# A change to a kernel

A Trainium2 kernel in raw Bass. Each change is traced through the code before it is run; then its result is given, and at the end why.

## The inputs

From the reference program:

~~~python
D_MODEL = 1024
BATCH = 1
SEQ = 256
DEPTH = 1
MIX_WIDTH = D_MODEL
POOL_WIDTH = MIX_WIDTH // 2
POOL_WINDOWS = (2, 4, 8, 16)
N_POOL_GROUPS = len(POOL_WINDOWS)
POOL_GROUP_WIDTH = POOL_WIDTH // N_POOL_GROUPS
ATTN_WIDTH = MIX_WIDTH - POOL_WIDTH
HEAD_DIM = 64
N_HEADS = ATTN_WIDTH // HEAD_DIM
IN_WIDTH = POOL_WIDTH + 3 * ATTN_WIDTH + N_HEADS
D_FF = 4 * D_MODEL
BLOCK_Q = 128
LN_EPS = 1e-5
NEG_INF = -1e30
ALPHA = float((2.0 * DEPTH) ** 0.25)
BETA = float((8.0 * DEPTH) ** -0.25)
DEPTH_2 = 2
N_MIXERS = 4
EPS = 1e-6
D_FF_2 = 2816
REL_BUCKETS = 32
REL_MAX_DIST = 2048
REL_HEADS = 8
A_HEADS = 8
A_HEAD_DIM = D_MODEL // A_HEADS
IDX_HEADS = 8
IDX_DIM = 64
TOPK_MAX = 256
Q_BLOCK = 128
A_SPLITS = (D_MODEL, 2 * D_MODEL, 3 * D_MODEL,
            3 * D_MODEL + IDX_HEADS * IDX_DIM,
            3 * D_MODEL + IDX_HEADS * IDX_DIM + IDX_DIM)
A_IN = 3 * D_MODEL + IDX_HEADS * IDX_DIM + IDX_DIM + IDX_HEADS
B_CHUNK = 128
B_HALF = 3 * D_MODEL
B_GROUPS = 8
def setup_inputs(seed=0):
    out = dict(first_inputs(seed))
    for name, value in second_inputs(seed + 1).items():
        if name != "x":
            out[name + "_2"] = value
    return out
def setup_inputs(seed=0):
    import zlib
    import numpy as np
    out = dict(_drawn_inputs(seed))
    spreads = {}
    factors = {'b_b_in_2': 3.995, 'b_ln_g_2': 3.398, 'b_ln_b_2': 8.0, 'b_b_sp_2': 3.303}
    for name, (base, spread) in spreads.items():
        noise = np.random.default_rng([zlib.crc32(name.encode()), seed]).standard_normal(out[name].shape)
        drawn = base * np.exp(spread * noise) if base else spread * noise
        out[name] = __import__('jax').numpy.asarray(drawn.astype(out[name].dtype))
    for name, factor in factors.items():
        out[name] = (out[name] * factor).astype(out[name].dtype)
    return out
~~~

## The kernel

This version passes the check below. Parts that the changes do not touch are left out, as marked.

~~~python
from collections import namedtuple
from contextlib import ExitStack
import numpy as np
import concourse.bass as bass
from concourse import mybir
F32 = mybir.dt.float32
F32R = mybir.dt.float32r
ACT = mybir.ActivationFunctionType
ALU = mybir.AluOpType
AX_X = mybir.AxisListType.X
P = 128
SEQ = 256
TT = SEQ // P
D = 1024
KD = D // P
N = 512
SLAB = 2048
RAW = 3
RING = 6
VW = 1024
VRING = 3
WIDTH = 512
HEADS = 8
DH1, DH2 = 64, 128
DI = 64
DFF1, DFF2, HALF_B = 4096, 2816, 3072
GROUP_B = HALF_B // 8
TOPK = 64
# ... lines 29 to 32 left out
BUCKETS, MAX_DIST = 32, 2048
DISTS = 384
# ... lines 35 to 38 left out
def column_slabs(w, cols):
    part = w[:, cols].reshape(2, 4, P, N)
# ... lines 41 to 43 left out
def wide_slab(w):
    out = np.zeros((KD, P, 256), w.dtype)
    out[:, :, :w.shape[1]] = w.reshape(KD, P, -1)
    return out.transpose(1, 0, 2).reshape(1, P, SLAB)
# ... lines 48 to 55 left out
class Splits:
    def __init__(self, one, total):
        self.next, self.one, self.total = 0, one, total
    def upto(self, end):
        while self.next < min(end, self.total):
            self.one(self.next)
            self.next += 1
def spread(ap, dims):
    return bass.AP(tensor=ap.tensor, offset=ap.offset, ap=[ap.ap[0]] + dims)
# ... lines 65 to 76 left out
def build(nc, dr):
    with ExitStack() as ctx:
        def sb(name, shape, dt=F32):
            return ctx.enter_context(nc.sbuf_tensor(name, shape, dt))
        def also(name, shape, words):
            return nc.alloc_sbuf_tensor_at(name, shape, F32, offset=nc.sbuf_base - 4 * words)
        def sem(name):
            return ctx.enter_context(nc.semaphore(name))
        def stage(name, signals, first=0, count=0):
            return namedtuple(name, "first end " + signals)(
                first, first + count, *[sem(f"{name}_{s}") for s in signals.split()])
# ... lines 88 to 94 left out
        hl = sb("hl", [P, 2, 2, N], F32R)
# ... lines 96 to 98 left out
        reg = sb("reg", [P, 7168])
        idr = sb("idr", [P, P], F32R)
        idf = sb("idf", [P, P])
        causal = sb("causal", [P, P])
        st = sb("st", [P, 192])
        acc = ctx.enter_context(nc.psum_tensor("acc", [P, 4, N], F32))
        mm = ctx.enter_context(nc.psum_tensor("mm", [P, 2, N], F32))
        tp = ctx.enter_context(nc.psum_tensor("tp", [P, 2, N], F32))
        SQ, RSTD, VAR, MV, BN, WI, BSP, PSC, BF, LRSTD = 0, 2, 4, 6, 10, 82, 98, 106, 110, 166
        CQ, MX, NEG, RS, REC, HALF, TOP = 112, 128, 132, 140, 148, 152, 156
        U1, V1, QT1, KT1, CF, NCF, GZ, GE = 0, 1024, 2048, 3072, 4096, 4352, 4608, 4864
        POOLW, BUCK, TABLE, REL, ONES = 5120, 5632, 6016, 6400, 6656
        QT2, KT2, V2, KI, SCORE, SEL = 0, 2048, 4096, 6144, 6400, 6656
        VB, WSP = 0, 6144
        raw_loaded = [sem(f"raw_loaded{i}") for i in range(RAW)]
        vec_loaded = [sem(f"vec_loaded{i}") for i in range(VRING)]
        hi_done, lo_done, slab_used = sem("hi_done"), sem("lo_done"), sem("slab_used")
        const_loaded, half_set, idr_ready = sem("const_loaded"), sem("half_set"), sem("idr_ready")
        small_loaded, bands_loaded, h_loaded = sem("small_loaded"), sem("bands_loaded"), sem("h_loaded")
        x_loaded, x_hi, x_lo = [sem("x_loaded0"), sem("x_loaded1")], sem("x_hi"), sem("x_lo")
        table_ready, table_copied = sem("table_ready"), sem("table_copied")
        table_stored, tables_stored = sem("table_stored"), sem("tables_stored")
        bias_loaded, wsp_loaded, wsp_masked = sem("bias_loaded"), sem("wsp_loaded"), sem("wsp_masked")
        vector_step, stored = sem("vector_step"), sem("stored")
        LAYER = "var_ready eps_added rstd_ready"
        FUSED = "unit_ready gate_ready hid_ready hl_hi hl_ready tp_ready ht_ready acc_ready"
        PROJ = "unit_ready evac"
        ATT = ("sc_ready bias_ready p_ready tp_ready pt_ready pv_ready att_ready "
# ... lines 127 to 130 left out
        def norm_stage(i, split_to=0):
            return Norm(TT * max(i - 1, 0), 2 * TT * i, split_to, *norm_sems)
        at = [0]
        def slabs(n):
# ... lines 135 to 141 stand in the diff
        l0 = stage("l0", LAYER)
        mlp = stage("mlp", FUSED, **slabs(4 * (DFF1 // 512)))
        l1 = stage("l1", LAYER)
        ffa = stage("ffa", FUSED, **slabs(3 * (DFF2 // 256)))
        a_in = stage("a_in", PROJ, **slabs(15))
        idx = stage("idx", "rel_ready relu_ready rel_used sel_ready")
        att2 = stage("att2", ATT)
        a_out = stage("a_out", "acc_ready", **slabs(4))
# ... lines 150 to 155 left out
        SLABS = at[0]
# ... lines 157 to 159 left out
        n0, n1, n2, n3, n4, n5, n6, n7 = (norm_stage(i, end) for i, end in enumerate(
            (f_mlp.start, f_ffa.start, ffa.end + RING, f_ffb.start, f_ffc.start, ffc.end + RING,
             f_ffd.start, 0)))
        def unit_list(stg, parts):
            out, m, ready = [], stg.first, 0
            for kind, dest, step, factor in parts:
                for i in range(1 if kind == "wide" else 2):
                    last = kind == "wide" or i == 1
                    ready += not last
                    out.append(Unit(
                        kind=kind, m=m, i=i, last=last, to=dest + i * step, factor=factor,
                        wait=(slab_used, m + (1 if kind == "wide" else 2)) if last
                        else (stg.unit_ready, ready)))
# ... lines 173 to 190 stand in the diff
        def half_of(head):
            return 64 * (head % 4 // 2), (2 * (head // 4) + head % 2) * SEQ
# ... lines 193 to 196 left out
        def key_blocks(g):
            return sum(t + 1 for t, _ in GROUPS[:g])
        def xn_tile(t):
            return hid[:, :] if t == 0 else hlf[:, 1, :]
        def acc_done(eng, src, t):
            if t == 0:
                eng.wait_ge(src.acc_ready, 1)
            else:
                eng.wait_ge(slab_used, src.end)
        def unit_done(eng, stg, f, c, t, i):
            if t == 0:
                eng.wait_ge(stg.unit_ready, c + 1 + i * f.period)
            else:
                eng.wait_ge(slab_used, f.up[c] + 2 + i * f.slabs)
# ... lines 211 to 324 left out
        def _(act):
# ... lines 326 to 330 left out
            splits = Splits(hi, SLABS)
# ... lines 332 to 350 left out
            def fused(stg, f, gate, width):
# ... lines 352 to 357 left out
                def turned(c, t, i):
                    for j in range(f.rows):
                        g = f.rows * (2 * c + t) + j
                        act.wait_ge(stg.tp_ready, g + 1 + i * 2 * f.rows * f.period)
                        nc.scalar.activation(ht[:, t, :, 2 * j:2 * j + 2, :],
                                             tp[:, g % 2, :].rearrange("p (i q n) -> p i q n", i=2, q=2),
                                             ACT.Copy).then_inc(stg.ht_ready, 1)
# ... lines 365 to 386 left out
            def silu_gate(stg, f, n):
                def gate(c, t, i):
                    unit_done(act, stg, f, c, t, i)
                    if c == 0:
                        act.wait_ge(n.rstd_ready, n.tiles + t + 1)
# ... lines 392 to 400 left out
                  .then_inc(mlp.gate_ready, 1)
            def gelu_gate(c, t, i):
# ... lines 403 to 409 stand in the diff
                        act.wait_ge(a.tp_ready, key_blocks(g))
                    keys = P * (GROUPS[g][0] + 1)
                    s = scores_of(g)
                    for i in range(4):
                        r = 4 * (g % 2) + i
                        ins = nc.scalar.activation(
                            hid[:, place_of(g) + i * keys:place_of(g) + (i + 1) * keys],
                            s[:, i, :], ACT.Exp, bias=st[:, NEG + r:NEG + r + 1],
                            accum_out=st[:, RS + r:RS + r + 1])
                    ins.then_inc(a.p_ready, 1)
                def turned(g):
                    if g >= 2:
                        act.wait_ge(a.pv_ready, g)
                    for kb in range(GROUPS[g][0] + 1):
                        n = key_blocks(g) + kb
                        act.wait_ge(a.tp_ready, n + 1)
                        nc.scalar.activation(ptf[:, place_of(g) + kb * N:place_of(g) + (kb + 1) * N],
                                             tp[:, n % 2, :], ACT.Copy).then_inc(a.pt_ready, 1)
                def to_xt(t):
                    for j in range(tiles // 4):
                        tp_to_xt(a.xtp_ready, tiles // 4 * t + j, base + 4 * j, t, a.hi_ready)
                exps(0)
                exps(1)
                between()
                turned(0)
# ... lines 435 to 440 stand in the diff
                to_xt(1)
            for j in range(2):
                act.dma_start(hlf[:, j, :], dr["x_turned"][:, j, :]).then_inc(x_loaded[j], 16)
            for j in range(2):
                act.wait_ge(x_loaded[j], 16)
                nc.scalar.activation(xt[:, 0, 4 * j:4 * j + 4, :].rearrange("p k n -> p (k n)"),
                                     hlf[:, j, :], ACT.Copy).then_inc(x_hi, 1)
                splits.upto(j + 1)
# ... lines 449 to 456 stand in the diff
                    act.wait_ge(gates.abs_ready, 1)
# ... lines 458 to 471 stand in the diff
            fused(ffa, f_ffa, silu_gate(ffa, f_ffa, n1), 256)
            norm(n2, first=True)
            def relus(g):
# ... lines 475 to 477 left out
                keys = 4 * P * (GROUPS[g][0] + 1)
                nc.scalar.activation(by_head(hlf[:, g % 2, 0:keys]), scores_of(g), ACT.Relu, scale=DI ** -0.5)\
                  .then_inc(idx.relu_ready, 1)
            for n, u in enumerate(A_UNITS):
# ... lines 482 to 489 stand in the diff
            fused(ffc, f_ffc, silu_gate(ffc, f_ffc, n4), 256)
            norm(n5)
            for n, u in enumerate(B_UNITS):
                splits.upto(u.m + RING)
                v = reg[:, u.to:u.to + N]
                act.wait_ge(b_in.evac, n + 1)
# ... lines 496 to 502 left out
        def _(dve):
            steps = [0]
            def step(ins):
                steps[0] += 1
                ins.then_inc(vector_step, 1)
                dve.wait_ge(vector_step, steps[0])
            def lo(m, f=None, i=0):
                dve.wait_ge(hi_done, m + 1 + (i * f.slabs if f else 0))
                nc.vector.tensor_tensor(wlo[:, m % RING, :], raw[:, m % RAW, :], whi[:, m % RING, :],
                                        ALU.subtract).then_inc(lo_done, 1)
            splits = Splits(lo, SLABS)
            def half(t, j):
# ... lines 515 to 523 left out
            def layer(l, src, t, v, after=None):
# ... lines 525 to 539 left out
                for j in range(2):
                    ins = nc.vector.scalar_tensor_tensor(
# ... lines 542 to 556 left out
            def add_acc(n, src, t, factor, v=None):
# ... lines 558 to 560 left out
                for j in range(2):
                    ins = nc.vector.scalar_tensor_tensor(half(t, j), acc[:, 2 * t + j, :], factor, half(t, j),
# ... lines 563 to 619 left out
            def mixed_unit(c, t, i):
# ... lines 621 to 634 left out
                for g, a, b in mix_pieces(c):
                    y = hid[:, t * N + a:t * N + b]
                    ins = nc.vector.scalar_tensor_tensor(y, mm[:, 1, a:b], st[:, BSP + g:BSP + g + 1], y,
# ... lines 638 to 641 left out
            def normalize_v(c, t):
# ... lines 643 to 647 left out
                step(nc.vector.scalar_tensor_tensor(x, x, st[:, MV + 2 * t:MV + 2 * t + 1],
                                                    vec_of(v, N, (c % 2) * N), ALU.subtract, ALU.mult))
# ... lines 650 to 656 stand in the diff
                    s = scores_of(g)
                    post(g, s)
                    if g >= 2:
                        dve.wait_ge(a.p_ready, g - 1)
                    mx, neg = st[:, MX:MX + 4], st[:, NEG + 4 * (g % 2):NEG + 4 * (g % 2) + 4]
                    step(nc.vector.tensor_reduce(mx, s, AX_X, ALU.max))
                    if a is att1:
                        cq = st[:, CQ + 8 * t + 4 * hh:CQ + 8 * t + 4 * hh + 4]
                        step(nc.vector.tensor_tensor(mx, mx, cq, ALU.add))
                        nc.vector.tensor_tensor(neg, cq, mx, ALU.subtract).then_inc(a.bias_ready, 1)
                    else:
                        nc.vector.tensor_scalar(neg, mx, -1.0, None, ALU.mult).then_inc(a.bias_ready, 1)
                def scaled(g):
                    dve.wait_ge(a.pv_ready, g + 1)
                    r = RS + 4 * (g % 2)
                    step(nc.vector.reciprocal(st[:, REC:REC + 4], st[:, r:r + 4]))
                    if g == 2:
                        dve.wait_ge(a.xtp_ready, tiles // 4)
                    hh = GROUPS[g][1]
                    nc.vector.tensor_tensor(by_head(att[:, hh * 4 * width:(hh + 1) * 4 * width]),
# ... lines 677 to 680 left out
                def turned(t):
                    for j in range(tiles // 4):
                        tp_to_xt(a.hi_ready, tiles // 4 * t + j, base + 4 * j, t, a.xt_ready)
# ... lines 684 to 694 stand in the diff
            def evacuate(stg, n, u):
                dve.wait_ge(*u.wait)
                if u.kind == "wide" and stg is w_in:
                    nc.vector.tensor_scalar(reg[0:HEADS, GZ:GZ + SEQ], mm[0:HEADS, n % 2, 0:SEQ],
                                            st[0:HEADS, BF:BF + 1], None, ALU.add).then_inc(gates.z_ready, 1)
                    return
                if u.kind == "wide":
                    nc.vector.tensor_copy(reg[:, KI:KI + SEQ], mm[:, n % 2, 0:SEQ])
                    nc.vector.tensor_scalar(st[:, WI:WI + 16], mm[:, n % 2, SEQ:SEQ + 16],
                                            HEADS ** -0.5, None, ALU.mult).then_inc(stg.evac, 1)
                    return
                to = hid[:, u.i * N:(u.i + 1) * N] if u.to < N and u.kind == "turned" and u is not None \
                    and stg is a_in and u.m == A_UNITS[QI_UNIT].m else reg[:, u.to:u.to + N]
                if u.factor is None:
                    ins = nc.vector.tensor_copy(to, mm[:, n % 2, :])
                else:
                    ins = nc.vector.tensor_scalar(to, mm[:, n % 2, :], u.factor, None, ALU.mult)
                ins.then_inc(stg.evac, 1)
            for j in range(2):
                k = slice(4 * j, 4 * j + 4)
                dve.wait_ge(x_hi, j + 1)
                nc.vector.tensor_tensor(xt[:, 1, k, :].rearrange("p k n -> p (k n)"), hlf[:, j, :],
                                        xt[:, 0, k, :].rearrange("p k n -> p (k n)"), ALU.subtract)\
                  .then_inc(x_lo, 1)
# ... lines 719 to 725 stand in the diff
                    z, e = reg[0:HEADS, GZ:GZ + SEQ], reg[0:HEADS, GE:GE + SEQ]
                    cf = reg[0:HEADS, CF:CF + SEQ]
                    dve.wait_ge(gates.ln_ready, 1)
                    step(nc.vector.scalar_tensor_tensor(z, z, 0.0, e, ALU.min, ALU.subtract))
                    step(nc.vector.tensor_tensor_scan(cf, reg[0:HEADS, ONES:ONES + SEQ], z, 0.0,
# ... lines 731 to 747 stand in the diff
                for p in range(2):
                    dve.wait_ge(pool.y_ready, p + 1)
# ... lines 750 to 754 left out
                          .then_inc(pool.y_scaled, 1)
                dve.wait_ge(pool.hi_ready, 1)
# ... lines 757 to 765 stand in the diff
                to_xt(n0, t)
            fused(mlp, f_mlp, squared_unit, N)
            for t in range(TT):
                layer(l1, mlp, t, 2).then_inc(n1.sum_ready, 1)
                dve.wait_ge(n1.sum_ready, n1.tiles + t + 1)
# ... lines 771 to 775 left out
            norm(n2, ffa, 0.5, 5, first=True)
# ... lines 777 to 783 stand in the diff
                    w = WI + 8 * t + 4 * hh + i
                    if hh == 0 and i == 0:
                        step(nc.vector.tensor_scalar(score, rel, st[:, w:w + 1], 0.0, ALU.mult, ALU.add))
                    elif i < 3:
                        step(nc.vector.scalar_tensor_tensor(score, rel, st[:, w:w + 1], score,
                                                            ALU.mult, ALU.add))
                    else:
# ... lines 791 to 812 stand in the diff
                keys = P * (t + 1)
                bias = htf[:, :].rearrange("p (i n) -> p i n", i=HEADS)[:, 4 * hh:4 * hh + 4, SEQ - keys:SEQ]
# ... lines 815 to 822 stand in the diff
            fused(ffc, f_ffc, gated_unit(ffc, f_ffc), 256)
# ... lines 824 to 829 left out
            for n, u in enumerate(B_UNITS):
# ... lines 831 to 833 left out
                if n < 2:
                    dve.wait_ge(n5.rstd_ready, n5.tiles + n + 1)
                nc.vector.scalar_tensor_tensor(reg[:, u.to:u.to + N], mm[:, n % 2, :],
                                               st[:, RSTD + u.i:RSTD + u.i + 1],
                                               vec_of(9 + n // 4, N, (n // 2 % 2) * N), ALU.mult, ALU.add)\
                  .then_inc(b_in.evac, 1)
# ... lines 840 to 853 left out
        def _(pe):
            def product(out, a, b, first, last):
                nc.tensor.matmul(out, a[0], b[0], start=first, stop=False)
                nc.tensor.matmul(out, a[0], b[1], start=False, stop=False)
                return nc.tensor.matmul(out, a[1], b[0], start=False, stop=last)
            def x_tile(k, t):
                return [xt[:, i, k, t * P:(t + 1) * P] for i in range(2)]
# ... lines 861 to 864 left out
            def row(m, k, half):
                return [w[:, m % RING, k * D + half * N:k * D + (half + 1) * N] for w in (whi, wlo)]
            def wide(m, k, start, n):
# ... lines 868 to 879 left out
            def project(stg, n, u, between=None):
                if n >= 2:
                    if stg is not w_in or n - 2 < GATE_UNIT:
                        pe.wait_ge(stg.evac, n - 1)
                    elif n - 2 == GATE_UNIT:
                        pe.wait_ge(gates.z_ready, 1)
                    else:
                        pe.wait_ge(stg.evac, n - 2)
                if u.kind == "tokens":
                    token_unit(n % 2, u.m, u.i, u.last, stg.unit_ready, between=between)
                elif u.kind == "turned":
                    for j in range(2):
                        for k in range(KD):
                            if k % 4 == 0:
                                pe.wait_ge(lo_done, u.m + k // 4 + 1)
# ... lines 895 to 897 left out
                            if u.last and j == 1 and k % 4 == 3:
                                ins.then_inc(slab_used, 1)
                    if not u.last:
                        ins.then_inc(stg.unit_ready, 1)
                else:
                    pe.wait_ge(lo_done, u.m + 1)
                    for k in range(KD):
                        ins = product(mm[:, n % 2, 0:SEQ], wide(u.m, k, 0, P), x_all(k), k == 0, k == KD - 1)
                    if stg is a_in:
                        for t in range(TT):
                            for k in range(KD):
# ... lines 909 to 931 stand in the diff
                    g = 2 * t + j
                    pe.wait_ge(n.xn_ready, n.halves + g + 1)
                    if g >= 2:
                        pe.wait_ge(n.xt_ready, n.halves + g - 1)
                    for k in range(4):
                        ins = nc.tensor.transpose(tp[:, g % 2, k * P:(k + 1) * P],
                                                  src[:, (4 * j + k) * P:(4 * j + k + 1) * P], idf[:, :])
                    ins.then_inc(n.tp_ready, 1)
            def fused(stg, f, norm, following=None, source=None, spatial=None, at=4):
# ... lines 941 to 987 left out
                if norm is not None:
                    if at == KD:
                        turn_tile()
                    pe.wait_ge(norm.xt_ready, norm.halves + 4)
# ... lines 992 to 1005 left out
                down(last, 0, 0)
# ... lines 1007 to 1024 stand in the diff
                        n = key_blocks(g) + kb
                        if n >= 2:
                            pe.wait_ge(a.pt_ready, n - 1)
                        for i in range(4):
                            p = place_of(g) + (i * (t + 1) + kb) * P
# ... lines 1030 to 1036 stand in the diff
                        for kb in range(t + 1):
                            p = place_of(g) + kb * N + i * P
                            ins = nc.tensor.matmul(mm[:, g % 2, i * width:(i + 1) * width], ptf[:, p:p + P],
                                                   value(kb, 4 * hh + i), start=kb == 0, stop=kb == t)
                    ins.then_inc(a.pv_ready, 1)
                def turn_att(t):
                    pe.wait_ge(a.att_ready, 2 * t + 2)
                    for j in range(tiles // 4):
                        g = tiles // 4 * t + j
                        if g >= 2:
                            pe.wait_ge(a.xt_ready, g - 1)
                        for k in range(4):
                            ins = nc.tensor.transpose(tp[:, g % 2, k * P:(k + 1) * P],
                                                      att[:, (4 * j + k) * P:(4 * j + k + 1) * P], idf[:, :])
                        ins.then_inc(a.xtp_ready, 1)
# ... lines 1052 to 1069 stand in the diff
                             reg[0:BUCKETS, BUCK:BUCK + DISTS], start=True, stop=True).then_inc(table_ready, 1)
            pe.wait_ge(gates.cf_ready, 1)
            pe.wait_ge(const_loaded, 32)
            for t in range(TT):
# ... lines 1074 to 1088 stand in the diff
                    return nc.tensor.matmul(out, reg[:, U1 + t * N + g * P:U1 + t * N + (g + 1) * P],
                                            band[:, b:b + P], start=first, stop=last)
# ... lines 1091 to 1097 left out
                for p in range(2):
                    pe.wait_ge(pool.d_copied, p + 1)
                    for q in range(2):
                        g = 2 * p + q
                        ins = nc.tensor.matmul(mm[:, p, q * SEQ:(q + 1) * SEQ],
                                               reg[:, POOLW + g * P:POOLW + (g + 1) * P],
                                               htf[:, g * SEQ:(g + 1) * SEQ], start=True, stop=True)
# ... lines 1105 to 1113 stand in the diff
            pe.wait_ge(n1.xt_ready, n1.halves + 2)
            fused(ffa, f_ffa, n1, at=KD)
            turn_norm(n2, 0)
            pe.wait_ge(n2.xt_ready, n2.halves + 2)
            def index_scores(g):
                t, hh = GROUPS[g]
                if g == 0:
                    pe.wait_ge(a_in.evac, QI_UNIT + 1)
                if g >= 2:
                    pe.wait_ge(idx.relu_ready, g - 1)
                keys = P * (t + 1)
                for i in range(4):
                    head = 4 * hh + i
                    r, c = half_of(head)
                    ins = nc.tensor.matmul(scores_of(g)[:, i, :],
# ... lines 1129 to 1149 stand in the diff
            fused(ffc, f_ffc, n4, lambda: turn_norm(n5, 0))
            pe.wait_ge(n5.xt_ready, n5.halves + 2)
            for n, u in enumerate(B_UNITS):
                project(b_in, n, u, (4, lambda: turn_norm(n5, 1)) if n == 0 else None)
                if n == 0:
                    pe.wait_ge(n5.xt_ready, n5.halves + 4)
            pe.wait_ge(b_in.evac, len(B_UNITS))
# ... lines 1157 to 1167 left out
            pe.wait_ge(n6.xt_ready, n6.halves + 2)
            fused(ffd, f_ffd, n6)
def mix_pieces(c):
    out, at = [], c * N
    while at < (c + 1) * N:
        g = at // GROUP_B
        end = min((g + 1) * GROUP_B, (c + 1) * N)
# ... lines 1175 to 1187 left out
def bucket_rows():
    d = np.maximum(SEQ - 1 - np.arange(DISTS), 0)
    half = BUCKETS // 2
# ... lines 1191 to 1193 left out
def kernel(**inputs):
# ... lines 1195 to 1197 left out
    x, w_in, w_mix = a["x"][0], a["w_in"][0], a["a_w_in_2"][0]
    q = WIDTH
    fout = 4 * WIDTH
    gate = np.zeros((D, P), w_in.dtype)
    gate[:, :HEADS] = w_in[:, fout:fout + HEADS]
    qi, ki = 3 * D, 3 * D + HEADS * DI
    key = w_mix[:, ki:ki + DI]
    index = np.concatenate([key, key, w_mix[:, ki + DI:ki + DI + HEADS]], 1)
# ... lines 1206 to 1210 left out
    def cols(w, start):
        return column_slabs(w, np.r_[start:start + N])
    def paired(w, start):
# ... lines 1214 to 1225 stand in the diff
           ffn(1, 1)])
    g2 = a["norm_g_2"]
# ... lines 1228 to 1231 left out
    for j in range(3):
        part = slice(j * D, (j + 1) * D)
# ... lines 1234 to 1262 left out
~~~

## The check

Each version is built for the chip and then run in the instruction-level simulator with its race detector on. The run must end, and the outputs must be finite and agree with the reference within bounds. A version can fail by a data race, a semaphore race, a deadlock, NaN or inf, wrong values, a read of memory that it has not written, or a refusal by the build. The simulator fills memory that was never written with NaN and refuses most reads of bytes that still belong to an earlier tile. The race detector takes semaphore waits and drains, with what follows from them, as order. Queue order serves between TensorE's matmuls and transposes, except in the row-tile case below; on another engine it does not order a compute instruction's write after an earlier compute instruction's read, whatever the distance. It also counts as data races, when nothing orders them, two engines on one PSUM bank and 32-partition quadrant, reads included; two matmuls from different row tiles of one tiling mode into one bank and quadrant; and two Pool instructions in which different Q7 cores both read or both write the same 16 partitions, the cores being counted from each operand's start partition. A wait on an engine's compute instruction covers its earlier compute instructions. Most reads of SBUF or PSUM bytes last written under another tensor's name are refused, padding included.

## Change 1, to the kernel above

~~~diff
--- before.py
+++ after.py
@@ -135,7 +135,7 @@
             at[0] += n
             return dict(first=at[0] - n, count=n)
         w_in = stage("w_in", PROJ, **slabs(9))
-        gates = stage("gates", "z_ready abs_ready exp_ready ln_ready cf_ready cq_ready cq_copied")
+        gates = stage("gates", "z_ready abs_ready exp_ready ln_ready cf_ready nc_hi nc_ready cq_ready")
         pool = stage("pool", "d_ready d_copied y_ready y_scaled hi_ready xt_ready")
         att1 = stage("att1", ATT)
         w_out = stage("w_out", "acc_ready", **slabs(4))
@@ -173,18 +173,20 @@
                 m += 1 if kind == "wide" else 2
             assert m == stg.end
             return out
-        IN_UNITS = unit_list(w_in, [("tokens", U1, N, None), ("wide", 0, 0, None), ("tokens", V1, N, None),
-                                    ("turned", QT1, N, DH1 ** -0.5), ("turned", KT1, N, None)])
+        IN_UNITS = unit_list(w_in, [("tokens", V1, N, None), ("wide", 0, 0, None), ("turned", QT1, N, DH1 ** -0.5),
+                                    ("turned", KT1, N, None), ("tokens", U1, N, None)])
         A_UNITS = unit_list(a_in, [("tokens", V2, D, None), ("wide", 0, 0, None), ("turned", -1, N, None),
-                                   ("tokens", V2 + N, D, None),
                                    ("turned", QT2, N, None), ("turned", QT2 + D, N, None),
-                                   ("turned", KT2, N, None), ("turned", KT2 + D, N, None)])
+                                   ("turned", KT2, N, None), ("turned", KT2 + D, N, None),
+                                   ("tokens", V2 + N, D, None)])
         B_UNITS = unit_list(b_in, [("tokens", VB + c * N, HALF_B, None) for c in range(HALF_B // N)])
         GATE_UNIT = 2
         QI_UNIT = 4
-        INDEX_AFTER = {6: 0, 8: 1, 10: 2, 12: 3}
+        INDEX_AFTER = {4: 0, 5: 1, 8: 2, 9: 3}
+        SELECT_AFTER = {6: (0, 0), 7: (0, 1), 10: (1, 0), 11: (1, 1)}
         GROUPS = [(t, hh) for t in range(TT) for hh in range(2)]
         ptf, att = hlf[:, 0, :], hlf[:, 1, :]
+        nc_hi, nc_lo = hl[0:HEADS, 1, 1, 0:SEQ], hl[0:HEADS, 1, 1, SEQ:2 * SEQ]
         def scores_of(g):
             pair = acc[:, 2 * (g % 2):2 * (g % 2) + 2, :].rearrange("p b (i n) -> p (b i) n", i=2)
             return pair[:, :, 0:P * (GROUPS[g][0] + 1)]
@@ -403,7 +405,7 @@
                 act.wait_ge(mixb.unit_taken, 2 * c + t + 1 + i * 2 * f_mix.period)
                 nc.scalar.activation(hid[:, t * N:(t + 1) * N], hid[:, t * N:(t + 1) * N],
                                      ACT.Gelu_apprx_tanh).then_inc(mixb.gate_ready, 1)
-            def attention(a, tiles, base, between):
+            def attention(a, tiles, base, end, between):
                 def exps(g):
                     act.wait_ge(a.bias_ready, g + 1)
                     if g >= 2:
@@ -435,6 +437,7 @@
                 turned(1)
                 exps(2)
                 to_xt(0)
+                splits.upto(end)
                 turned(2)
                 exps(3)
                 turned(3)
@@ -449,8 +452,8 @@
             splits.upto(4)
             act.wait_ge(const_loaded, 32)
             nc.scalar.activation(idr[:, :], idf[:, :], ACT.Copy).then_inc(idr_ready, 1)
-            for u in IN_UNITS:
-                if u is IN_UNITS[GATE_UNIT + 2]:
+            for n, u in enumerate(IN_UNITS):
+                if n == GATE_UNIT + 2:
                     z, e = reg[0:HEADS, GZ:GZ + SEQ], reg[0:HEADS, GE:GE + SEQ]
                     act.wait_ge(gates.z_ready, 1)
                     nc.scalar.activation(e, z, ACT.Abs).then_inc(gates.abs_ready, 1)
@@ -458,14 +461,15 @@
                     nc.scalar.activation(e, e, ACT.Exp, scale=-1.0).then_inc(gates.exp_ready, 1)
                     act.wait_ge(gates.exp_ready, 1)
                     nc.scalar.activation(e, e, ACT.Ln, bias=1.0).then_inc(gates.ln_ready, 1)
+                if n == GATE_UNIT + 4:
+                    act.wait_ge(gates.cf_ready, 1)
+                    nc.scalar.activation(nc_hi, reg[0:HEADS, NCF:NCF + SEQ], ACT.Copy).then_inc(gates.nc_hi, 1)
                 splits.upto(u.m + RING)
             def pooled():
                 act.wait_ge(pool.y_scaled, 4)
                 nc.scalar.activation(xt[:, 0, 0:4, :].rearrange("p k n -> p (k n)"), htf[:, 1024:2048],
                                      ACT.Copy).then_inc(pool.hi_ready, 1)
-                splits.upto(w_in.end + RING)
-            attention(att1, WIDTH // P, WIDTH // P, pooled)
-            splits.upto(w_out.first + RING)
+            attention(att1, WIDTH // P, WIDTH // P, w_in.end + RING, pooled)
             norm(n0, squares=False)
             fused(mlp, f_mlp, relu_gate, N)
             norm(n1)
@@ -482,8 +486,7 @@
                 splits.upto(u.m + RING)
                 if n in INDEX_AFTER:
                     relus(INDEX_AFTER[n])
-            attention(att2, D // P, 0, lambda: splits.upto(a_in.end + RING))
-            splits.upto(a_out.first + RING)
+            attention(att2, D // P, 0, a_in.end + RING, lambda: None)
             norm(n3)
             fused(ffb, f_ffb, silu_gate(ffb, f_ffb, n3), 256)
             norm(n4)
@@ -650,7 +653,7 @@
                 nc.vector.scalar_tensor_tensor(x, x, st[:, LRSTD + t:LRSTD + t + 1],
                                                vec_of(v + 1, N, (c % 2) * N), ALU.mult, ALU.add)\
                   .then_inc(vln.done, 1)
-            def attention(a, width, tiles, base, post, between):
+            def attention(a, width, tiles, base, end, post, between):
                 def maxima(g):
                     t, hh = GROUPS[g]
                     dve.wait_ge(a.sc_ready, g + 1)
@@ -684,11 +687,13 @@
                 maxima(0)
                 maxima(1)
                 between()
+                maxima(2)
                 scaled(0)
-                maxima(2)
                 scaled(1)
+                splits.upto(end - 1)
+                turned(0)
                 maxima(3)
-                turned(0)
+                splits.upto(end)
                 scaled(2)
                 scaled(3)
                 turned(1)
@@ -719,7 +724,7 @@
                 splits.upto(j + 1)
             step(nc.vector.memset(reg[0:HEADS, ONES:ONES + SEQ], 1.0))
             dve.wait_ge(small_loaded, 6 * 16)
-            for n, u in enumerate(IN_UNITS):
+            for n, u in enumerate(IN_UNITS[:-1]):
                 splits.upto(u.m + RING)
                 evacuate(w_in, n, u)
                 if n == GATE_UNIT + 3:
@@ -731,17 +736,22 @@
                                                       ALU.mult, ALU.add))
                     nc.vector.tensor_scalar(reg[0:HEADS, NCF:NCF + SEQ], cf, -1.0, None, ALU.mult)\
                       .then_inc(gates.cf_ready, 1)
-            dve.wait_ge(table_ready, 1)
-            nc.vector.tensor_copy(reg[0:HEADS, TABLE:TABLE + DISTS], tp[0:HEADS, 1, 0:DISTS])\
-              .then_inc(table_copied, 1)
-            dve.wait_ge(gates.cq_ready, 1)
-            step(nc.vector.tensor_copy(st[:, CQ:CQ + 16], tp[:, 0, 0:16]))
+                    dve.wait_ge(gates.nc_hi, 1)
+                    nc.vector.tensor_tensor(nc_lo, reg[0:HEADS, NCF:NCF + SEQ], nc_hi, ALU.subtract)\
+                      .then_inc(gates.nc_ready, 1)
+                if n == len(IN_UNITS) - 2:
+                    dve.wait_ge(table_ready, 1)
+                    nc.vector.tensor_copy(reg[0:HEADS, TABLE:TABLE + DISTS], tp[0:HEADS, 1, 0:DISTS])\
+                      .then_inc(table_copied, 1)
+                    dve.wait_ge(gates.cq_ready, 1)
+                    step(nc.vector.tensor_copy(st[:, CQ:CQ + 16], tp[:, 0, 0:16]))
             dve.wait_ge(const_loaded, 32)
             def mask_diagonal(g, s):
                 keys = P * (GROUPS[g][0] + 1)
                 d = s[:, :, keys - P:keys]
                 step(nc.vector.tensor_tensor(d, d, spread(causal[:, :], [[0, 4], [1, P]]), ALU.add))
             def pooled():
+                evacuate(w_in, len(IN_UNITS) - 1, IN_UNITS[-1])
                 for p in range(2):
                     dve.wait_ge(pool.d_ready, p + 1)
                     nc.vector.tensor_copy(htf[:, p * N:(p + 1) * N], mm[:, p, :]).then_inc(pool.d_copied, 1)
@@ -757,9 +767,7 @@
                 nc.vector.tensor_tensor(xt[:, 1, 0:4, :].rearrange("p k n -> p (k n)"), htf[:, D:2 * D],
                                         xt[:, 0, 0:4, :].rearrange("p k n -> p (k n)"), ALU.subtract)\
                   .then_inc(pool.xt_ready, 1)
-                splits.upto(w_in.end + RING)
-            attention(att1, DH1, WIDTH // P, WIDTH // P, mask_diagonal, pooled)
-            splits.upto(w_out.first + RING)
+            attention(att1, DH1, WIDTH // P, WIDTH // P, w_in.end + RING, mask_diagonal, pooled)
             dve.wait_ge(h_loaded, 16 * TT)
             for t in range(TT):
                 layer(l0, w_out, t, 0, lambda j, ins: ins.then_inc(n0.xn_ready, 1))
@@ -777,7 +785,7 @@
             def index(g):
                 t, hh = GROUPS[g]
                 keys = P * (t + 1)
-                score, sel = reg[:, SCORE:SCORE + keys], reg[:, SEL + t * SEQ:SEL + t * SEQ + keys]
+                score = reg[:, SCORE:SCORE + keys]
                 dve.wait_ge(idx.relu_ready, g + 1)
                 for i in range(4):
                     rel = hlf[:, g % 2, i * keys:(i + 1) * keys]
@@ -791,22 +799,28 @@
                         nc.vector.scalar_tensor_tensor(score, rel, st[:, w:w + 1], score, ALU.mult, ALU.add)\
                           .then_inc(idx.rel_used, 1)
                         dve.wait_ge(idx.rel_used, g + 1)
-                if hh == 0:
-                    return
-                diagonal = reg[:, SCORE + keys - P:SCORE + keys]
-                step(nc.vector.tensor_tensor(diagonal, diagonal, causal[:, :], ALU.add))
-                for r in range(TOPK // 8):
+            def select(t, part):
+                keys = P * (t + 1)
+                score, sel = reg[:, SCORE:SCORE + keys], reg[:, SEL + t * SEQ:SEL + t * SEQ + keys]
+                if part == 0:
+                    diagonal = reg[:, SCORE + keys - P:SCORE + keys]
+                    step(nc.vector.tensor_tensor(diagonal, diagonal, causal[:, :], ALU.add))
+                for r in range(TOPK // 16):
                     step(nc.vector.max(out=st[:, TOP:TOP + 8], in_=score))
                     step(nc.vector.match_replace(out=score, in_to_replace=st[:, TOP:TOP + 8],
                                                  in_values=score, imm_value=TAKEN))
+                if part == 0:
+                    return
                 step(nc.vector.tensor_scalar(sel, score, TAKEN / 2, MASKED, ALU.is_gt, ALU.mult))
                 diagonal = reg[:, SEL + t * SEQ + keys - P:SEL + t * SEQ + keys]
                 step(nc.vector.tensor_tensor(diagonal, diagonal, causal[:, :], ALU.add))
-            for n, u in enumerate(A_UNITS):
+            for n, u in enumerate(A_UNITS[:-1]):
                 splits.upto(u.m + RING)
                 evacuate(a_in, n, u)
                 if n in INDEX_AFTER:
                     index(INDEX_AFTER[n])
+                if n in SELECT_AFTER:
+                    select(*SELECT_AFTER[n])
             dve.wait_ge(bias_loaded, 16)
             def bias_and_select(g, s):
                 t, hh = GROUPS[g]
@@ -815,8 +829,8 @@
                 step(nc.vector.scalar_tensor_tensor(s, s, DH2 ** -0.5, bias, ALU.mult, ALU.add))
                 sel = reg[:, SEL + t * SEQ:SEL + t * SEQ + keys]
                 step(nc.vector.tensor_tensor(s, s, spread(sel, [[0, 4], [1, keys]]), ALU.add))
-            attention(att2, DH2, D // P, 0, bias_and_select, lambda: splits.upto(a_in.end + RING))
-            splits.upto(a_out.first + RING)
+            attention(att2, DH2, D // P, 0, a_in.end + RING, bias_and_select,
+                      lambda: evacuate(a_in, len(A_UNITS) - 1, A_UNITS[-1]))
             norm(n3, a_out, 1.0, 6)
             fused(ffb, f_ffb, gated_unit(ffb, f_ffb), 256)
             norm(n4, ffb, 0.5, 7)
@@ -909,23 +923,19 @@
                                 ins = product(mm[:, n % 2, SEQ + 8 * t:SEQ + 8 * t + 8], x_tile(k, t),
                                               wide(u.m, k, P, 8), k == 0, k == KD - 1)
                     ins.then_inc(slab_used, 1)
-            def out_slabs(stg, following=None):
+            def out_slab(stg, t, j):
                 n = stg.end - stg.first
-                for t in range(TT):
-                    for j in range(n):
-                        m = stg.first + j
-                        if t == 0:
-                            pe.wait_ge(lo_done, m + 1)
-                        elif j == n - 1 and following is not None:
-                            following()
-                        for k in range(2):
-                            for half in range(2):
-                                ins = product(acc[:, 2 * t + half, :], x_tile(2 * j + k, t), row(m, k, half),
-                                              j == 0 and k == 0, j == n - 1 and k == 1)
-                        if t == 1:
-                            ins.then_inc(slab_used, 1)
-                        elif j == n - 1:
-                            ins.then_inc(stg.acc_ready, 1)
+                m = stg.first + j
+                if t == 0:
+                    pe.wait_ge(lo_done, m + 1)
+                for k in range(2):
+                    for half in range(2):
+                        ins = product(acc[:, 2 * t + half, :], x_tile(2 * j + k, t), row(m, k, half),
+                                      j == 0 and k == 0, j == n - 1 and k == 1)
+                if t == 1:
+                    ins.then_inc(slab_used, 1)
+                elif j == n - 1:
+                    ins.then_inc(stg.acc_ready, 1)
             def turn_norm(n, t, src=None):
                 src = xn_tile(t) if src is None else src
                 for j in range(2):
@@ -1007,18 +1017,18 @@
                 down(last - 1, 1, 0)
                 turn(last, 1, 0)
                 down(last, 1, 0)
-            def attention(a, score, value, width, between):
+            def attention(a, score, value, width, out, between, following):
                 tiles = HEADS * width // P
-                def scores(g):
+                def scores(g, turn_after=None):
                     t, hh = GROUPS[g]
                     if g >= 2:
                         pe.wait_ge(a.p_ready, g - 1)
-                    keys = P * (t + 1)
-                    s = scores_of(g)
                     for i in range(4):
-                        ins = score(s[:, i, :], t, 4 * hh + i, keys)
+                        if i == turn_after:
+                            turn_att(0)
+                        ins = score(scores_of(g)[:, i, :], t, 4 * hh + i, P * (t + 1))
                     ins.then_inc(a.sc_ready, 1)
-                def values(g):
+                def turn_probs(g):
                     t, hh = GROUPS[g]
                     pe.wait_ge(a.p_ready, g + 1)
                     for kb in range(t + 1):
@@ -1030,7 +1040,9 @@
                             ins = nc.tensor.transpose(tp[:, n % 2, i * P:(i + 1) * P], hid[:, p:p + P],
                                                       idf[:, :])
                         ins.then_inc(a.tp_ready, 1)
-                    pe.wait_ge(a.pt_ready, key_blocks(g + 1) if g < 3 else 6)
+                def values(g):
+                    t, hh = GROUPS[g]
+                    pe.wait_ge(a.pt_ready, key_blocks(g) + t + 1)
                     if g >= 2:
                         pe.wait_ge(a.att_ready, g - 1)
                     for i in range(4):
@@ -1052,18 +1064,35 @@
                 scores(0)
                 scores(1)
                 between()
+                turn_probs(0)
+                turn_probs(1)
+                scores(2)
                 values(0)
-                scores(2)
                 values(1)
-                scores(3)
-                turn_att(0)
+                scores(3, turn_after=2)
+                if a is att1:
+                    pe.wait_ge(pool.xt_ready, 1)
                 pe.wait_ge(a.xt_ready, tiles // 4)
+                turn_probs(2)
+                out_slab(out, 0, 0)
                 values(2)
+                turn_probs(3)
+                out_slab(out, 0, 1)
                 values(3)
+                out_slab(out, 0, 2)
+                out_slab(out, 0, 3)
                 turn_att(1)
-                pe.wait_ge(a.xt_ready, tiles // 2)
+                if a is att2:
+                    pe.wait_ge(a.xt_ready, tiles // 2)
+                out_slab(out, 1, 0)
+                out_slab(out, 1, 1)
+                if a is att1:
+                    pe.wait_ge(a.xt_ready, tiles // 2)
+                out_slab(out, 1, 2)
+                following()
+                out_slab(out, 1, 3)
             pe.wait_ge(x_lo, 1)
-            for n, u in enumerate(IN_UNITS):
+            for n, u in enumerate(IN_UNITS[:-1]):
                 project(w_in, n, u, (4, lambda: pe.wait_ge(x_lo, 2)) if n == 0 else None)
             pe.wait_ge(small_loaded, 6 * 16)
             nc.tensor.matmul(tp[0:HEADS, 1, 0:DISTS], reg[0:BUCKETS, REL:REL + HEADS],
@@ -1074,15 +1103,20 @@
                 ins = nc.tensor.transpose(tp[:, 0, 8 * t:8 * t + 8], reg[0:HEADS, CF + t * P:CF + (t + 1) * P],
                                           idf[0:HEADS, 0:HEADS])
             ins.then_inc(gates.cq_ready, 1)
-            pe.wait_ge(w_in.evac, len(IN_UNITS) - 1)
+            pe.wait_ge(w_in.evac, len(IN_UNITS) - 3)
+            pe.wait_ge(gates.nc_ready, 1)
+            pe.wait_ge(idr_ready, 1)
             def score1(out, t, head, keys):
                 r, c = half_of(head)
                 nc.tensor.matmul(out, reg[r:r + 64, QT1 + c + t * P:QT1 + c + (t + 1) * P],
                                  reg[r:r + 64, KT1 + c:KT1 + c + keys], start=True, stop=False)
-                return nc.tensor.matmul(out, spread(idf[0:HEADS, head:head + 1], [[0, P]]),
-                                        reg[0:HEADS, NCF:NCF + keys], start=False, stop=True)
+                pick = spread(idr[0:HEADS, head:head + 1], [[0, P]])
+                nc.tensor.matmul(out, pick, nc_hi[:, 0:keys], start=False, stop=False)
+                return nc.tensor.matmul(out, pick, nc_lo[:, 0:keys], start=False, stop=True)
             def pooled():
+                project(w_in, len(IN_UNITS) - 1, IN_UNITS[-1])
                 pe.wait_ge(bands_loaded, 16)
+                pe.wait_ge(w_in.evac, len(IN_UNITS) - 1)
                 band = h[:, :, :].rearrange("p t d -> p (t d)")
                 def banded(out, t, kind, g, first, last):
                     b = (4 * kind + g) * P
@@ -1105,9 +1139,8 @@
                     ins.then_inc(pool.y_ready, 1)
                 pe.wait_ge(pool.y_scaled, 4)
             attention(att1, score1, lambda kb, head: reg[:, V1 + kb * N + head * DH1:
-                                                         V1 + kb * N + (head + 1) * DH1], DH1, pooled)
-            pe.wait_ge(pool.xt_ready, 1)
-            out_slabs(w_out, lambda: turn_norm(n0, 0, h[:, 0, :]))
+                                                         V1 + kb * N + (head + 1) * DH1],
+                      DH1, w_out, pooled, lambda: turn_norm(n0, 0, h[:, 0, :]))
             pe.wait_ge(n0.xt_ready, n0.halves + 2)
             pe.wait_ge(idr_ready, 1)
             fused(mlp, f_mlp, n0, lambda: turn_norm(n1, 0), h[:, 1, :], at=KD)
@@ -1129,21 +1162,24 @@
                                            hid[r:r + 64, c + t * P:c + (t + 1) * P],
                                            reg[r:r + 64, KI:KI + keys], start=True, stop=True)
                 ins.then_inc(idx.rel_ready, 1)
-            for n, u in enumerate(A_UNITS):
+            for n, u in enumerate(A_UNITS[:-1]):
                 project(a_in, n, u, (6, lambda: turn_norm(n2, 1)) if n == 0 else None)
                 if n == 0:
                     pe.wait_ge(n2.xt_ready, n2.halves + 4)
                 if n in INDEX_AFTER:
                     index_scores(INDEX_AFTER[n])
-            pe.wait_ge(a_in.evac, len(A_UNITS))
+            pe.wait_ge(a_in.evac, len(A_UNITS) - 2)
             pe.wait_ge(idx.relu_ready, 4)
             def score2(out, t, head, keys):
                 c = head * SEQ
                 return nc.tensor.matmul(out, reg[:, QT2 + c + t * P:QT2 + c + (t + 1) * P],
                                         reg[:, KT2 + c:KT2 + c + keys], start=True, stop=True)
+            def last_unit():
+                project(a_in, len(A_UNITS) - 1, A_UNITS[-1])
+                pe.wait_ge(a_in.evac, len(A_UNITS))
             attention(att2, score2, lambda kb, head: reg[:, V2 + kb * D + head * DH2:
-                                                         V2 + kb * D + (head + 1) * DH2], DH2, lambda: None)
-            out_slabs(a_out, lambda: turn_norm(n3, 0))
+                                                         V2 + kb * D + (head + 1) * DH2],
+                      DH2, a_out, last_unit, lambda: turn_norm(n3, 0))
             pe.wait_ge(n3.xt_ready, n3.halves + 2)
             fused(ffb, f_ffb, n3, lambda: turn_norm(n4, 0))
             pe.wait_ge(n4.xt_ready, n4.halves + 2)
@@ -1214,12 +1250,12 @@
         heads = start + np.arange(HEADS * 64).reshape(2, 2, 2, 64)
         return column_slabs(w, heads.transpose(0, 2, 1, 3).reshape(-1))
     slabs = np.concatenate(
-        [cols(w_in, 0), wide_slab(gate), cols(w_in, 3 * q), paired(w_in, q), paired(w_in, 2 * q),
+        [cols(w_in, 3 * q), wide_slab(gate), paired(w_in, q), paired(w_in, 2 * q), cols(w_in, 0),
          row_slabs(a["w_out"][0]),
          fused_slabs(a["w_mlp1"][0], a["w_mlp2"][0], 512, DFF1 // 512, lambda c: np.r_[512 * c:512 * c + 512]),
          ffn(0, 0),
-         cols(w_mix, 2 * D), wide_slab(index), paired(w_mix, qi), cols(w_mix, 2 * D + N),
-         cols(w_mix, 0), cols(w_mix, N), cols(w_mix, D), cols(w_mix, D + N),
+         cols(w_mix, 2 * D), wide_slab(index), paired(w_mix, qi),
+         cols(w_mix, 0), cols(w_mix, N), cols(w_mix, D), cols(w_mix, D + N), cols(w_mix, 2 * D + N),
          row_slabs(a["a_w_out_2"][0]), ffn(0, 1), ffn(1, 0)]
         + [cols(b_in, HALF_B + N * c) for c in range(HALF_B // N)]
         + [fused_slabs(b_in, a["b_w_out_2"][0], 512, HALF_B // 512, lambda c: np.r_[512 * c:512 * c + 512]),
~~~

### Trace

1. The hunks in order:
 - gates: `cq_copied` is dropped; `nc_hi` and `nc_ready` are added.
 - Unit lists: w_in becomes V1, wide, QT1, KT1, U1; a_in moves `V2 + N` last. `INDEX_AFTER` changes, `SELECT_AFTER` is new, and `nc_hi`, `nc_lo` are slices of `hl`, partitions 0-7.
 - ACT attention takes `end` and splits after `to_xt(0)`; the input loop writes `nc_hi`; later splits are dropped.
 - DVE attention: `maxima(2)` moves ahead of `scaled(0)`, and `splits.upto(end - 1)` and `turned(0)` ahead of `maxima(3)`; `st` columns MX, NEG, RS and REC are involved.
 - DVE w_in loop drops its last unit, which `pooled` now evacuates; it writes `nc_lo`.
 - `index` is split into `index` and `select`, on `reg` SCORE and SEL.
 - PE: `out_slabs` becomes `out_slab`; `values` is split from `turn_probs`; output slabs are interleaved into attention; `score1` uses `idr`, `nc_hi`, `nc_lo`; last units run in `between`.
 - Host: the slabs are reordered.

2. Unit order against host slabs. w_in slabs: V1 0-1, wide 2, QT1 3-4, KT1 5-6, U1 7-8. The host list is `cols(w_in, 3 * q)`, gate, `paired` q, `paired` 2q, `cols(w_in, 0)`: it matches. The a_in host list also puts `cols(w_mix, 2 * D + N)` last. Both close.

3. w_in counts. There are 9 units, 8 of them raising `evac`. PE waits `len(IN_UNITS) - 3` = 6 before scores: units 0, 1, 3, 4, 5, 6, so QT1, KT1 and V1 are in. In `pooled`, PE waits 8, which DVE reaches through `evacuate(w_in, len(IN_UNITS) - 1, ...)`, its first line there. GATE_UNIT stays 2. The cf chain runs at DVE n = 5, while ACT reads NCF at n = 6 after its split up to 11; slab 10 re-uses ring slot 4, whose slab 4 unit 4 finishes earlier. DVE waits `gates.nc_hi`, which ACT raises after `cf_ready`. No cycle.

4. `nc_hi`, `nc_lo` bytes. Is `hl` shared with `hlf`? The declaration of `hlf` is among lines left out, so an overlap can only be supposed. If it overlaps, the slices lie at `hlf[:, 1, 512:1024]`; att1 writes `att[:, hh*256:(hh+1)*256]`, columns 0-511 only, and `turn_att` reads 4 blocks of 128. The x staging in `hlf` was read by DVE before `cf_ready`, which ACT waits for. Both slices are written and read under `hl`, with PE waiting `nc_ready` and `idr_ready`. Operands are F32R on both sides, 8 partitions, 128 or 256 columns. This closes.

5. PE attention and PSUM. `key_blocks` is 0, 1, 2, 4, 6. `turn_probs(0)` and `(1)` use tp banks 0 and 1; `values(0)` and `values(1)` wait `pt_ready` 1 and 2, so tp is free for `turn_att(0)`. Before `turn_probs(2)` PE waits `a.xt_ready, tiles // 4`. `out_slab(out, 0, 0)` writes acc banks 0-1, where scores(2) stood; `turn_probs(2)` waited `p_ready` 3, so `exps(2)` has read them. `out_slab(out, 1, 0)` writes banks 2-3 after `p_ready` 4. `values(2)` waits `att_ready` 1 before re-using mm bank 0. These close.

6. Deadlock over splits, att1: end = 9 + 6 = 15. `out_slab(out, 0, 0)` and `(0, 1)` need `lo_done` 10 and 11, already there. `(0, 2)` needs 12: DVE reaches 14 after `scaled(1)`, needing `hi_done` 14, which ACT makes after `to_xt(0)`. That needs `turn_att(0)`, which waits `att_ready` 2 from `scaled(0)` and `scaled(1)`, both before the split on DVE. Slab 14 needs slab 8 used, done in `between`. No cycle.

7. The DVE reorder and the statistics in `st`. `exps(g)` writes `accum_out=st[:, RS + r:...]` with `r = 4 * (g % 2) + i`. So g = 0 and g = 2 both write RS columns 140-143. `scaled(0)` reads them: `nc.vector.reciprocal(st[:, REC:REC + 4], st[:, r:r + 4])` with r = 140. Must `exps(2)` wait for `scaled(0)`? Its waits are all printed: `bias_ready, g + 1` = 3, and `tp_ready, key_blocks(2)` = 2.
 Before the change DVE ran `scaled(0)` then `maxima(2)`, so `bias_ready` 3 covered the reciprocal. Now `maxima(2)` raises 3 first, and DVE only then waits `pv_ready` 1 and reads. That cover is gone.

8. Does another chain restore it? `tp_ready` 2 comes from `turn_probs(1)`, which PE issues before `scores(2)` and `values(0)`. `scores(2)` waits `p_ready` 1, which `exps(0)` raises. ACT's preceding work is `exps(0)`, `exps(1)`, `between()`, `turned(0)`, `turned(1)`; `turned(g)` waits `pv_ready` only for g >= 2. `att_ready`, raised by `scaled`, is awaited by PE in `turn_att(0)` and `values(2)`, both after what `exps(2)` needs. `maxima(2)` waits `p_ready` 1 on its own account. Nothing leads from the reciprocal of `scaled(0)` to the four accumulator writes of `exps(2)`.
 The overview in the Trainium skill states that engines run in parallel and unsynchronised access to the same memory is a hazard. The read on DVE and the write on ACT touch the same four columns on all 128 partitions, unordered. The finding is a write-after-read race; a late read would also divide group 0 by group 2's sums.

9. The other slot and neighbours. `exps(3)` waits `bias_ready` 4 from `maxima(3)`, now after `scaled(1)`: RS 144-147 is covered. NEG for g = 2 is guarded by `p_ready` 1. REC and MX are DVE only and stepped. The same fault as in step 8 recurs in att2, whose ACT and DVE order is the same function.

10. `select`. Part 0 takes four rounds and part 1 four more, 64 entries in all as `TOPK // 8` gave. Units 6, 7 finish t = 0 before `index(2)` at unit 8 overwrites SCORE. SEL ends at 6656 + 512 = 7168, the width of `reg`. a_in has 13 units; PE waits evac 11, excluding one wide and the last, which covers all of QT2 and KT2. These close.

11. Weighing. One fault stands: `exps(2)` against `scaled(0)` on RS columns 140-143, first met in att1 and present on every schedule as missing order. The build shows no refusal and no wait cycle was found. Wrong values from the same overlap would be secondary, since the race detector reports the missing order itself. The forecast is a data race.

Verdict before the run: it fails with a data race (chance of passing: 4 in 100).

### Result

The version failed with a data race.

~~~text
RaceCondition: Single-core race (core 0)
WRITE(st) without proper synchronization with prior op READ(st) which is DVE instruction #51, but this WRITE is only synchronized with DVE instructions through #50.
Prior Instruction I-1662 : DVE Reciprocal wait:S[att1_pv_ready]>=1 out=[dt.float32@st_set+148:[[192, 128], [1, 4]]] in=[dt.float32@st_set+140:[[192, 128], [1, 4]]]  update:S[vector_step]++1
Current Instruction I-319 : ACT Activation wait:S[att1_tp_ready]>=2 out=[dt.float32@hid_set:[[1024, 128], [1, 256]], dt.float32@st_set+140:[[192, 128], [1, 1]]] in=[dt.float32@acc_set:[[2048, 128], [1, 256]], dt.float32@st_set+132:[[192, 128], [1, 1]], 1, 0] func=ActivationFunctionType.Exp 
~~~

## Trying a fix

Steps 7 and 8 already found it: I-1662 is the `reciprocal` of `scaled(0)`, reading `st` column 140, and I-319 is the ACT `Exp` of `exps(2)` with `accum_out` there, waiting only `att1_tp_ready` 2. ACT must await `att_ready` before group g reuses a slot; one wait serves both attentions.

~~~diff
--- before.py
+++ after.py
@@ -411,4 +411,5 @@
                     if g >= 2:
                         act.wait_ge(a.tp_ready, key_blocks(g))
+                        act.wait_ge(a.att_ready, g - 1)
                     keys = P * (GROUPS[g][0] + 1)
                     s = scores_of(g)
~~~

`scaled(0)` raises `att_ready` 1 after its stepped reciprocal, so the writes of `exps(2)` follow that read; 2 covers `exps(3)`. No cycle appears: `values(0)` needs `scores(2)` and `turned(0)`, both independent of `exps(2)`, and `scaled(1)` precedes `maxima(3)`. The count rests on left-out lines, but PE waits for the same values before reusing `mm`. A hidden second fault in the large reorder is the main risk. Chance of passing: 83 in 100.

The patched version passed the check.

The run confirms that `act.wait_ge(a.att_ready, g - 1)` cures the reported race and that no race is left in either attention; the patched version was not run on a chip. "waiting only `att1_tp_ready` 2" is false: `exps` also has `act.wait_ge(a.bias_ready, g + 1)`. "Must" is too strong, since `scaled(0)` before `maxima(2)` would do too. Where `scaled` raises `att_ready` is left out. Given up: `exps(2)` beside `scaled(0)`. For `exps(3)` the wait adds nothing.

## Why change 1 failed

The rule is the check's: a write needs a wait that covers the other engine's earlier read. Before the change, `scaled(0)` stood ahead of `maxima(2)` on DVE, so the `bias_ready` count that `exps(2)` awaits came after the reciprocal. On a chip, engines are unsynchronised, as the Trainium skill's overview says, so group 0 could be divided by group 2's sums; not run.

The trace in hindsight. Steps 7 and 8 decided it, and the message confirms their pair. Step 6 is right that there is no cycle, but `(0, 2)` does not depend on the split after `scaled(1)`: the DVE input loop already ran `splits.upto(u.m + RING)` with `u.m` 7 for the first U1 unit, so `lo_done` 13 covers all four slabs of `w_out`. Step 10 is false in its a_in counts: there are 15 units, the wide one raises `evac` too, and `len(A_UNITS) - 2` is 13, which leaves out just the two units of `V2 + N`; its conclusion that QT2 and KT2 are covered holds. Step 4 left the place of `hlf` open because its declaration is left out; the patched version keeps those slices, so the simulator accepts them. That att2 raced too, step 9, is likely and not shown by the message.

To carry over. When a reordering moves the instruction whose semaphore releases another engine's write ahead of a read of the same bytes, check whether any remaining wait of that write still covers the read.
